# A change to a kernel

A Trainium2 kernel in raw Bass. Each change is traced through the code before it is run; then its result is given, and at the end why.

## The inputs

From the reference program:

~~~python
D_MODEL = 1024
BATCH = 1
SEQ = 256
DEPTH = 2
N_EVEN = (DEPTH + 1) // 2
N_ODD = DEPTH // 2
HEAD_DIM = 64
ATT_HEADS = D_MODEL // (2 * HEAD_DIM)
ATT_WIDTH = ATT_HEADS * HEAD_DIM
ROPE_DIM = HEAD_DIM // 4
ROPE_THETA = 500000.0
DILATED_BRANCHES = ((128, 1), (512, 4), (2048, 16))
ATT_BLOCK = 128
NEG_INF = -1e30
SSM_WIDTH = D_MODEL - ATT_WIDTH
SSM_GROUP = 16
SSM_GROUPS = SSM_WIDTH // SSM_GROUP
SSM_STATE = 64
EVEN_IN = 3 * ATT_WIDTH + SSM_WIDTH
LRU_WIDTH = D_MODEL
LRU_BLOCKS = 4
LRU_BLOCK_DIM = LRU_WIDTH // LRU_BLOCKS
CONV_WIDTH = 4
RG_C = 8.0
FFN_HIDDEN = -(-8 * D_MODEL // (3 * 256)) * 256
NORM_EPS = 1e-6
GRID_W = 64
ROPE_THETA_2 = 10000.0
Q_BLOCK = 128
EPS = 1e-6
N_MIXERS = 2
N_MEM = 256
MEM_HEADS = 4
MEM_HEAD_DIM = 128
MEM_W = MEM_HEADS * MEM_HEAD_DIM
MLA_HEADS = 8
MLA_Q_RANK = 384
MLA_KV_RANK = 256
MLA_NOPE = 128
MLA_ROPE = 64
MLA_V = 128
MLA_IN_W = MLA_Q_RANK + MLA_KV_RANK + MLA_ROPE
GQA_HEADS = 8
GQA_KV_HEADS = 2
GQA_HEAD_DIM = 128
def setup_inputs(seed=0):
    out = dict(first_inputs(seed))
    for name, value in second_inputs(seed + 1).items():
        if name != "x":
            out[name + "_2"] = value
    return out
def setup_inputs(seed=0):
    import zlib
    import numpy as np
    out = dict(_drawn_inputs(seed))
    spreads = {}
    factors = {'s5_a_re': 8.0,
     'rg_conv_b': 2.902,
     'rg_b_r': 8.0,
     'rg_b_i': 8.0,
     'mem_norm_2': 8.0,
     'norm_mix_2': 6.133,
     'memq_norm_2': 8.0,
     'memk_norm_2': 8.0,
     'mla_q_a_norm_2': 8.0,
     'mla_kv_a_norm_2': 8.0,
     'mla_q_norm_2': 8.0,
     'mla_k_norm_2': 8.0,
     'gqa_q_norm_2': 8.0,
     'gqa_k_norm_2': 8.0}
    for name, (base, spread) in spreads.items():
        noise = np.random.default_rng([zlib.crc32(name.encode()), seed]).standard_normal(out[name].shape)
        drawn = base * np.exp(spread * noise) if base else spread * noise
        out[name] = __import__('jax').numpy.asarray(drawn.astype(out[name].dtype))
    for name, factor in factors.items():
        out[name] = (out[name] * factor).astype(out[name].dtype)
    return out
~~~

## The kernel

This version passes the check below. Parts that the changes do not touch are left out, as marked.

~~~python
import numpy as np
import concourse.bass as bass
from concourse import mybir
from collections import namedtuple
from contextlib import ExitStack
F = 2816
CH = 2048
NR = 3
NW = 3
EV_OUT = (0, 2, 4, 6)
def cut(name, lead, k0, nk, cols):
    return ("mat", name, lead, k0, nk, tuple(cols))
# ... lines 13 to 63 left out
def pack(inputs, order):
    out = np.zeros((len(order), 128, CH), np.float32)
    for n, pieces in enumerate(order):
        at = 0
# ... lines 68 to 98 left out
        elif name in ("s5_a_re", "s5_a_im"):
# ... lines 100 to 122 left out
def rope_tables(dim):
    row = np.repeat(np.arange(4, dtype=np.float32), 64)
# ... lines 125 to 127 left out
    cs, sn = [], []
# ... lines 129 to 155 left out
class Tally:
    def __init__(self):
        self.n = 0
    def up(self):
        self.n += 1
# ... lines 161 to 167 stand in the diff
    lama lamd zo zt xg conv cph cpl gt tg odth odaa b4 b1 b2 b3 b8 b9 b10
    mt mhi mlo msq qpr kz vm z nz gturn gout ct cth ctl gq kv kpp kpt qpp qpt"""
Signals = namedtuple("Signals", SIGNALS)
NAMED_RSTD = """row0 p10 p11 row1 p20 p21 row2 mem0 memk0 p30 p31 row3 p40 p41 row4
    zq zk mem1 zm pe memk1 qp n0 nk0 n1 nk1 row5 row6 g3 g2 g0 g1 row7"""
RSTD = numbered(NAMED_RSTD)
HSQ = counted(("memk0", 8), ("zq", 2), ("zk", 2), ("zm", 8), ("pe", 2), ("memk1", 8), ("qp", 2), ("n0", 8), ("nk0", 8),
              ("n1", 8), ("nk1", 8), ("g3", 8), ("g2", 4), ("g0", 8), ("g1", 8))
NZ = counted(*((n, 2) for n in "memk0 zq zk zm kp memk1 qp n0 nk0 n1 nk1 g3 g2 g0 g1".split()))
ZEV = counted(*((n, 2) for n in "za zb zc z2 z0 zk0 vt0 z1 zk1 vt1 g3 g2 g0 g1".split()))
GT = counted(("memk0", 2), ("qmt", 2), ("memk1", 2), ("qt0", 2), ("kt0", 2), ("qt1", 2), ("kt1", 2),
             ("g3", 2), ("g2", 1), ("g0", 2), ("g1", 2))
SO = dict(memk0=8, zq=20, zk=22, zm=26, pe=24, memk1=8, qp=42, n0=34, nk0=8, n1=34, nk1=8, g3=26, g2=20, g0=8, g1=34)
def program(nc, A, PLAN, NCH):
    f32, f32r, i32 = mybir.dt.float32, mybir.dt.float32r, mybir.dt.int32
    ALU, ACT, AX = mybir.AluOpType, mybir.ActivationFunctionType, mybir.AxisListType
    MUL, ADD, SUB = ALU.mult, ALU.add, ALU.subtract
# ... lines 185 to 190 left out
    with top:
        S = Signals(*[top.enter_context(nc.semaphore("s_" + n)) for n in SIGNALS.split()])
# ... lines 193 to 195 left out
        X = sb("X", [128, 2, 1024])
        HTh, HTl = sb("HTh", [128, 8, 256], f32r), sb("HTl", [128, 8, 256], f32r)
# ... lines 198 to 205 left out
        RAW = sb("RAW", [128, NR, CH])
        WH, WL = sb("WH", [128, NW, CH], f32r), sb("WL", [128, NW, CH], f32r)
# ... lines 208 to 210 left out
        st = sb("st", [128, 64])
        mh = sb("mh", [128, 16])
        YG = sb("YG", [128, 2, 1024])
        JK = sb("JK", [128, 1024])
        PS = top.enter_context(nc.psum_tensor("PS", [128, 8, 512], f32))
# ... lines 216 to 267 left out
        with ExitStack() as sc:
# ... lines 269 to 271 left out
            XC = sb("XC", [128, 8, 256])
# ... lines 273 to 276 left out
            HS, MN = XC, YG
            scope.pop()
        FB[1] = ffn_buffers("ffn1")
        with ExitStack() as sc:
# ... lines 281 to 287 left out
            ZA, ZB, ZC, ZD = (sb(f"Z{i}", [128, 2, 512]) for i in range(4))
# ... lines 289 to 314 left out
        WHEN = (3, 5, 5, 5, 5, 3, 3, 3)
# ... lines 316 to 320 left out
        def turn_n(ed, t, j):
            return 4 * ed + 2 * t + j + 1
        def htlo_n(ed, t, k):
            return 16 * ed + 8 * t + k + 1
# ... lines 325 to 328 left out
        HEADS2 = [dict(parts=[(QMT[:, h, :], KM[:, 0, h, :])], v=[VM[:, 0, kt, 128 * h:128 * h + 128] for kt in range(2)],
                       banks=(4, 5), at=128 * h) for h in range(4)]
        HEADS2 += [dict(parts=[(QTn[:, h, :], KTn[:, h, :]), (QTp[:, h, :], KPT[:, :])],
                        v=[VV[:, kt, 128 * h:128 * h + 128] for kt in range(2)],
                        banks=((6, 7), (4, 5))[h // 4], at=128 * (h % 4)) for h in range(8)]
        HEADS3 = [dict(parts=[(QMg[:, h, :], KM[:, 1, h, :])], v=[VM[:, 1, kt, 128 * h:128 * h + 128] for kt in range(2)],
                       banks=(4, 5), at=128 * h) for h in range(4)]
        HEADS3 += [dict(parts=[(QTg[:, h, :], KTg[:, h // 4, :])],
                        v=[Zg[2][:, kt, 256 + 128 * (h // 4):384 + 128 * (h // 4)] for kt in range(2)],
                        banks=((6, 7), (4, 5))[h // 4], at=128 * (h % 4)) for h in range(8)]
        def pe(e):
# ... lines 340 to 343 left out
            def transp(out, src):
                p = src.shape[0]
                return e.transpose(out, src, ident[0:p, 0:p])
            def product(c, out, src, k, t, w, start, stop):
                hi, lo = src
                ts = slice(128 * t, 128 * t + 128)
                return mm3(out, hi[:, k, ts], lo[:, k, ts], WH[:, c % NW, w], WL[:, c % NW, w], start, stop)
            def four(b, src, jp, before=None):
                for j in range(2):
                    for t in range(2):
                        if before:
                            before(j, t)
# ... lines 356 to 363 stand in the diff
                        k = 4 * j + i
# ... lines 365 to 386 stand in the diff
                k = 0
                for ci, c in enumerate(cs):
                    e.wait_ge(S.lo, c + 4)
                    last = min(k + per, nkt) - 1
                    while k <= last:
                        for t in range(2):
                            if before:
                                before(k, t)
                            w = slice(off + (k % per) * N, off + (k % per + 1) * N)
                            tk = product(c, PS[:, banks[t], 0:N], src, k, t, w, k == 0, k == nkt - 1)
                        if k == last:
                            tk.then_inc(keep or S.used, 1)
                        for fn in at[k] if at and k in at else ():
                            fn()
                        k += 1
                    if hook:
# ... lines 403 to 411 stand in the diff
                for ci, c in enumerate(cs[:-2]):
                    e.wait_ge(S.lo, c + 4)
                    before(ci)
                    for t in range(2):
                        for k in (2 * ci, 2 * ci + 1):
                            tk = both(c, k, t)
                    tk.then_inc(S.used, 1)
                    if ci == 0 and behind:
                        behind()
                for t in range(2):
                    for i in range(4):
                        c = cs[n - 2 + i // 2]
# ... lines 424 to 438 stand in the diff
                def fold(g):
                    b = 4 + g % 2
# ... lines 441 to 455 left out
                wide_mm(cs[22:], ed + 1, lambda k: ydst(f, k), lambda ci: e.wait_ge(S.ylo, fold_n(f, ci)), lambda: fold(10))
# ... lines 457 to 658 left out
            rows_mm(PLAN["ev_k"], 4, 8, 512, HT, (0, 1), k_free,
                    at={0: [lambda: b_u(1)], 1: [direct_terms], 3: [lambda: c_h(0)], 5: [lambda: b_u(2)]})
            rows_mm(PLAN["ev_v"], 4, 8, 512, HT, (2, 3), v_free,
                    at={0: [lambda: c_h(1), lambda: b_u(3)], 3: [q_turn], 5: [lambda: c_h(2)], 6: [k_turn]})
# ... lines 663 to 714 left out
            wide_mm(PLAN["od_out"], 3, lambda k: (YAh, YAl, k), lambda ci: e.wait_ge(S.b10, ci + 1),
                    free0=lambda: e.wait_ge(S.vm, 2))
            gain_turn(KZ, "memk0", (6, 7))
            ffn(1, 3, lambda: e.wait_ge(S.gout, GT["memk0"] + 2))
            def c_turn(ks, b):
                for i, k in enumerate(ks):
                    for t in range(2):
# ... lines 722 to 725 left out
                        src = ZA[:, t, 128 * k:128 * k + 128] if k < 3 else ZB[:, t, 128 * (k - 3):128 * (k - 3) + 128]
# ... lines 727 to 821 left out
            gain_turn(Zg[2], "g2", (2, 3), tiles=2)
            def fill3(h):
                if h == 0:
                    rows_mm(PLAN["gqa1"], 4, 8, 512, HT, (6, 7), evacuated("g0"))
                elif h == 3:
                    gain_turn(Zg[0], "g0", (2, 3), lambda jp: e.wait_ge(S.ptd, 12 + 3 - jp))
                elif h == 4:
                    gain_turn(Zg[1], "g1", (2, 3), lambda jp: e.wait_ge(S.ptd, 12 + 4) if jp else e.wait_ge(S.gout, GT["g0"] + 1))
            def ready3(h):
                if h == 0:
                    e.wait_ge(S.gout, GT["g3"] + 2)
                elif h == 4:
                    e.wait_ge(S.gout, GT["g0"] + 2)
                elif h == 8:
                    e.wait_ge(S.gout, GT["g1"] + 2)
            def tfree3(h):
                if h == 0:
                    e.wait_ge(S.gout, GT["g2"] + 1)
                elif h == 1:
                    e.wait_ge(S.z, ZEV["g2"] + 2)
                elif h == 3:
                    e.wait_ge(S.gout, GT["g0"] + 2)
                elif h == 4:
                    e.wait_ge(S.gout, GT["g1"] + 2)
            def pvfree3(h):
                if h == 4:
                    e.wait_ge(S.z, ZEV["g1"] + 2)
            attention(20, HEADS3, P3, PT3, Y3, ready3, fill3, tfree3, pvfree3)
            wide_mm(PLAN["out1"], 7, lambda k: (YAh, YAl, k), lambda ci: e.wait_ge(S.ol, 11 + ci) if ci < 4 else None)
            ffn(3, 7)
        def act(e):
# ... lines 853 to 865 stand in the diff
            GAINS = (("norm_mix_pre", 0), ("norm_ffn_pre", 0), ("norm_mix_pre", 8), ("norm_ffn_pre", 8),
                     ("norm_mix_2", 0), ("norm_ffn_2", 0), ("norm_mix_2", 8), ("norm_ffn_2", 8))
            def turn(ed, t, then=None):
                name, gi = GAINS[ed]
                ts = slice(128 * t, 128 * t + 128)
                for j in range(2):
                    e.wait_ge(S.turn, turn_n(ed, t, j))
                    for i in range(4):
                        k = 4 * j + i
                        tk = copy(HTh[:, k, ts], PS[:, 4 + 2 * t + j, 128 * i:128 * i + 128], col(name, gi + k))
# ... lines 876 to 894 stand in the diff
                row_squares(ed)
                feed(cs[0])
# ... lines 897 to 902 left out
            def wide_mm(cs, ed, behind=None, after=()):
                post = 1 <= ed <= 4
                for ci, c in enumerate(cs[:-2]):
                    if ci == 0 and behind:
                        behind()
                    feed(c)
                    if ci < len(after):
                        after[ci]()
# ... lines 911 to 922 stand in the diff
                def tanh(g):
                    p = FPAIRS[g % 3]
                    e.wait_ge(S.used, cs[2 * g + 1] + 1)
                    if g == 0:
                        e.wait_ge(S.rsx, f + 1)
                    for t in range(2):
                        if g > 1:
                            e.wait_ge(S.sg, gt_n(f, g - 2, t))
                        e.activation(TH[:, g % 2, t, :], PS[:, p[t], 0:256], ACT.Tanh, scale=st[:, 4 + t:5 + t]).then_inc(S.th, 1)
# ... lines 932 to 942 left out
                wide_mm(cs[22:], ed + 1, lambda: fold(10))
            def head_squares(name, zs, nh, d):
# ... lines 945 to 958 stand in the diff
            def gain_turn(name, dst, gain, bks, tiles=4):
                for jp in range(tiles // 2):
                    e.wait_ge(S.gturn, GT[name] + jp + 1)
                    copy(dst(2 * jp), pair(bks[jp]), gain).then_inc(S.gout, 1)
            def mem_hi(i):
                for j in range(4):
                    e.wait_ge(S.mt, 4 * i + j + 1)
                    for k in (2 * j, 2 * j + 1):
                        tk = copy(HTh[:, k, :], PS[:, 4 + j, 256 * (k % 2):256 * (k % 2) + 256], col("mem_norm_2", k))
                    tk.then_inc(S.mhi, 1)
            def mem_squares(i):
# ... lines 970 to 976 stand in the diff
            def mem_v(i, bks):
                for t in range(2):
                    copy(VM[:, i, t, :], PS[:, bks[t], :], st[:, 16 + t:17 + t]).then_inc(S.vm, 1)
# ... lines 980 to 982 left out
            e.wait_ge(S.fills, 1)
            copy(st[:, 62:64], mh[:, 0:2])
# ... lines 985 to 995 left out
            def angles(q):
# ... lines 997 to 1005 left out
                if q == 0:
                    e.wait_ge(S.fills, 3)
# ... lines 1008 to 1082 left out
            def attention0():
                for h in range(10):
                    if h < 8:
                        for t in range(2):
# ... lines 1087 to 1090 left out
                            e.activation(P0[:, h % 2, t, 0:n], SM0[:, h % 2, t, 0:n], ACT.Exp, bias=M0[:, h, t:t + 1], scale=-1.0,
                                         accum_out=den0[:, t, h:h + 1]).then_inc(S.ex, 1)
                    if 0 <= h - 1 < 8:
                        dst, src = PT0[:, (h - 1) % 2, :, :].rearrange("p t k -> p (t k)"), PS[:, 2 + (h - 1) % 2, :]
# ... lines 1095 to 1202 left out
            def mem_norm():
# ... lines 1204 to 1282 left out
            def attention(base, heads, P, M, den, fill):
                def scores(h):
# ... lines 1285 to 1287 left out
                    for t in range(2):
                        e.activation(P[:, h % 2, t, :], PS[:, h % 2, 256 * t:256 * t + 256], ACT.Exp, bias=M[:, h, t:t + 1],
                                     accum_out=den[:, t, h:h + 1]).then_inc(S.ex, 1)
# ... lines 1291 to 1327 left out
            e.wait_ge(S.hsq, HSQ["g3"] + 8)
# ... lines 1329 to 1333 left out
            e.wait_ge(S.hsq, HSQ["g2"] + 4)
            head_norm("g0", two(Zg[0]), 4, 128, "g0")
            def fill3(h):
# ... lines 1337 to 1339 left out
                elif h == 1:
                    feed(PLAN["gqa1"][1])
                    e.wait_ge(S.hsq, HSQ["g0"] + 8)
                    head_norm("g1", two(Zg[1]), 4, 128, "g1")
                elif h == 3:
                    gain_turn("g0", lambda j: QTg[:, j:j + 2, :], gqg[:, 1:2], (2, 3))
                elif h == 4:
                    gain_turn("g1", lambda j: QTg[:, 4 + j:6 + j, :], gqg[:, 1:2], (2, 3))
            attention(20, HEADS3, P3, M3, den3, fill3)
            wide_mm(PLAN["out1"], 7)
            ffn(3, 7)
            for t in range(2):
                e.wait_ge(S.x, x_n(8, t, 1))
                e.dma_start(A["out"][128 * t:128 * t + 128, 512:1024], X[:, t, 512:1024]).then_inc(S.c_o1, 16)
            e.wait_ge(S.c_o1, 32)
        def dve(e):
            n_split = [1]
# ... lines 1357 to 1367 stand in the diff
                    return e.tensor_tensor(out, src, hi.bitcast(f32), SUB)
                return e.scalar_tensor_tensor(out, src, gain, hi.bitcast(f32), MUL, SUB)
            GAINS = (("norm_mix_pre", 0), ("norm_ffn_pre", 0), ("norm_mix_pre", 8), ("norm_ffn_pre", 8),
                     ("norm_mix_2", 0), ("norm_ffn_2", 0), ("norm_mix_2", 8), ("norm_ffn_2", 8))
            def turn(ed, t, then=None):
                name, gi = GAINS[ed]
                ts = slice(128 * t, 128 * t + 128)
                for j in range(2):
                    e.wait_ge(S.hthi, turn_n(ed, t, j))
                    for i in range(4):
                        k = 4 * j + i
# ... lines 1379 to 1410 stand in the diff
                    feed(c)
                    if hook:
                        hook(ci)
            def wide_mm(cs, ed, behind=None, after=()):
                for ci, c in enumerate(cs[:-2]):
                    if ci == 0 and behind:
                        behind()
                    feed(c)
                    if ci < len(after):
# ... lines 1420 to 1429 stand in the diff
            def ffn(f, ed):
                cs = PLAN[FFNS[f]]
                TH, SG, AN = FB[f][2:]
                def gate(g):
                    p = FPAIRS[g % 3]
                    for t in range(2):
                        e.wait_ge(S.th, gt_n(f, g, t))
                        e.scalar_tensor_tensor(SG[:, g % 2, t, :], TH[:, g % 2, t, :], 1.0, PS[:, p[t], 0:256], ADD, MUL).then_inc(S.sg, 1)
# ... lines 1438 to 1447 left out
                e.wait_ge(S.rs, RSTD[f"row{ed}"])
                e.tensor_tensor(st[:, 6:8], st[:, 2:4], st[:, 2:4], MUL)
                e.tensor_scalar(st[:, 4:6], st[:, 2:4], 0.5, None, MUL).then_inc(S.rsx, 1)
# ... lines 1451 to 1456 left out
                wide_mm(cs[22:], ed + 1, lambda: fold(10))
            def mem_lo(i):
                for j in range(4):
# ... lines 1460 to 1472 stand in the diff
                    zv = z.rearrange("p (h d) -> p h d", d=d)
                    r = st[:, SO[name] + nh * n:SO[name] + nh * n + nh]
                    e.tensor_tensor(zv, zv, r.unsqueeze(2).to_broadcast([128, nh, d]), MUL).then_inc(S.nz, 1)
            def reduce_2pi(x, n):
                k = pd.n
                e.tensor_scalar(n, x, 1.0 / TWO_PI, MAGIC, MUL, ADD).then_inc(S.pd, pd.up())
                e.wait_ge(S.pd, pd.n)
                e.tensor_scalar(n, n, MAGIC, None, SUB).then_inc(S.pd, pd.up())
                for cc in (C1, C2, C3):
                    e.wait_ge(S.pd, pd.n)
                    e.scalar_tensor_tensor(x, n, -cc, x, MUL, ADD).then_inc(S.pd, pd.up())
# ... lines 1484 to 1506 left out
            e.wait_ge(S.pd, PD["g1"])
# ... lines 1508 to 1562 left out
            def table(q):
# ... lines 1564 to 1567 left out
                e.scalar_tensor_tensor(TN[:, :, :], Sn, MAGIC, C, SUB, SUB).then_inc(S.nr, 1)
# ... lines 1569 to 1571 left out
            def skip(q):
                two = lambda a: a.rearrange("p (t two) -> p two t", two=2)
                e.wait_ge(S.ch, q + 1)
                e.scalar_tensor_tensor(two(yq[:, q, :]), two(uT[:, q, :]), col("s5_d", q),
                                       PS[:, 7, 0:256].rearrange("p (two t) -> p two t", two=2), MUL, ADD).then_inc(S.ssm, 1)
            def rotate(q):
# ... lines 1578 to 1589 left out
                for r in range(2):
                    e.tensor_tensor(Gq[:, r, :, :], Gq[:, r, :, :], T2[:, 1 - r, :, :], SUB).then_inc(S.dv, dv.up())
                rotated[q] = dv.n
            def scan(q):
# ... lines 1594 to 1597 left out
                for r in range(2):
                    e.tensor_tensor_scan(flat(Gq[:, r, :, :]), flat(RT[:, 4 * q:4 * q + 4, :]), flat(Gq[:, r, :, :]), 0.0, MUL, ADD).then_inc(S.dv, dv.up())
                if q:
                    e.wait_ge(S.ch, q)
                e.wait_ge(S.dv, dv.n)
# ... lines 1603 to 1609 stand in the diff
            table(0)
            late_c()
# ... lines 1612 to 1643 left out
            def attention0():
# ... lines 1645 to 1654 left out
                for h in range(9):
                    step(h)
                    if h < 8:
                        for t in range(2):
# ... lines 1659 to 1663 left out
                            e.tensor_tensor_reduce(out=SM0[:, h % 2, t, 0:n], in0=PS[:, h % 2, 256 * t:256 * t + n], in1=cbias[:, t, 0:n],
                                                   scale=-1.0, scalar=3e38, op0=ADD, op1=ALU.min, accum_out=M0[:, h, t:t + 1]).then_inc(S.mx, 1)
# ... lines 1666 to 1736 left out
            e.tensor_scalar(L(3), L(2), 1.0 / 19, 1.0 / 17, MUL, ADD).then_inc(S.dv, dv.up())
            for m in (15, 13, 11, 9, 7, 5, 3, 1):
# ... lines 1739 to 1741 left out
                e.tensor_scalar(L(3), L(3), 1.0 / m, None, ADD).then_inc(S.dv, dv.up())
# ... lines 1743 to 1746 left out
            e.scalar_tensor_tensor(L(3), L(3), 2.0, L(4), MUL, ADD).then_inc(S.dv, dv.up())
# ... lines 1748 to 1766 left out
            feed(PLAN["rg1"][0])
            zeroed.append(gates_root(1))
# ... lines 1769 to 1777 stand in the diff
                for i, k in enumerate(ks):
# ... lines 1779 to 1785 stand in the diff
                    e.tensor_scalar(Z[:, t, 0:d], Z[:, t, 0:d], st[:, at:at + 1], None, MUL).then_inc(S.nz, 1)
            def rope_table(dst, tb, gr, d):
# ... lines 1788 to 1794 left out
            def rope(name, z, nh, d, t, tg, RP, RQ):
# ... lines 1796 to 1798 left out
                e.tensor_tensor(RP[:, 0:nh, :], zv, tg[:, 0, t, :].unsqueeze(1).to_broadcast([128, nh, d]), MUL).then_inc(S.dv, dv.up())
                for ax in range(2):
                    for f in range(2):
# ... lines 1802 to 1807 stand in the diff
                r = st[:, SO[name] + nh * t:SO[name] + nh * t + nh]
                e.wait_ge(S.rs, RSTD[name])
                e.wait_ge(S.dv, dv.n)
                e.tensor_tensor(zv, zv, r.unsqueeze(2).to_broadcast([128, nh, d]), MUL).then_inc(S.nz, 1)
            two = lambda Z: [Z[:, t, :] for t in range(2)]
            edge_mm(PLAN["mla_a"], 4)
            feed(PLAN["mla_a"][1])
# ... lines 1815 to 1821 stand in the diff
            table0 = dv.n
            rope_table(tg[:, 1, :, :, :], tb, GR[:, 1, :], 64)
# ... lines 1824 to 1828 left out
            feed(PLAN["mla_c"][0])
            mem_lo(1)
# ... lines 1831 to 1860 stand in the diff
            def attention(base, heads, M, den, PT, Y, fill):
                for h in range(14):
                    if h < 12:
                        e.wait_ge(S.qk, base + h + 1)
                        e.tensor_reduce(M[:, h, :], PS[:, h % 2, :].rearrange("p (t k) -> p t k", t=2), AX.X, ALU.max,
# ... lines 1866 to 1872 left out
                    if h >= 2 and (h - 2) % 4 == 3:
                        g = (h - 2) // 4
                        n0 = 2 + 2 * ((base - 8) // 4 + g)
                        bk = heads[4 * g]["banks"]
                        divide(0, slice(4 * g, 4 * g + 4), Y, den, bk, (0, 0), 512, 128, 2 * (base + 4 * g + 4), base + 4 * g + 4, n0 if g else 0)
# ... lines 1878 to 1888 stand in the diff
            attention(8, HEADS2, M2, den2, PT2, Y2, fill2)
            wide_mm(PLAN["out0"], 5)
# ... lines 1891 to 1895 left out
            e.wait_ge(S.c_gr, 32)
            for i in range(2):
# ... lines 1898 to 1913 stand in the diff
                if h == 0:
# ... lines 1915 to 1930 stand in the diff
            def mem_rows():
                for t in range(2):
                    e.dma_start(MN[:, t, :], A["mem"][128 * t:128 * t + 128, :]).then_inc(S.c_mem, 16)
            e.memset(mh[:, :], -0.5).then_inc(S.fills, 1)
            e.wait_ge(S.fills, 1)
            e.memset(hp[:, 0:1], TWO_PI / 4).then_inc(S.fills, 1)
            e.memset(hp[:, 1:2], MAGIC).then_inc(S.fills, 1)
            e.wait_ge(S.pd, PD["R2"])
            for q in range(4):
                e.tensor_copy(RT[:, 4 * q:4 * q + 4, :].rearrange("p (b h) t -> p b h t", b=2),
# ... lines 1941 to 1947 stand in the diff
            e.tensor_tensor(CFe[:, 0, :, :], CFo[:, 0, :, :], ar, MUL).then_inc(S.pp, 1)
            e.tensor_tensor(CP_[:, :, :], CFo[:, 1, :, :], ai, MUL).then_inc(S.pp, 1)
            e.wait_ge(S.pp, PP["e2"])
            e.tensor_tensor(CFe[:, 0, :, :], CFe[:, 0, :, :], CP_[:, :, :], ADD).then_inc(S.pp, 1)
# ... lines 1952 to 1954 left out
            e.tensor_tensor(CFe[:, 1, :, :], CFe[:, 1, :, :], CQ_[:, :, :], SUB).then_inc(S.pp, 1)
            ropes = Tally()
            e.wait_ge(S.pa, PA["rope"])
            for n, Z in enumerate((Qn, Kn)):
                for t in range(2):
# ... lines 1960 to 1970 left out
                    e.tensor_tensor(zv[:, :, 0:8], RA[:, :, 0:8], RB[:, :, 8:16], SUB).then_inc(S.ropes, ropes.up())
                    e.wait_ge(S.ropes, ropes.n)
                    tk = e.tensor_tensor(zv[:, :, 8:16], RA[:, :, 8:16], RB[:, :, 0:8], ADD)
                    if t:
                        tk.then_inc(S.rope, 1)
                    else:
# ... lines 1977 to 2025 stand in the diff
                    e.wait_ge(S.lo, c + 1)
                e.dma_start(RAW[:, c % NR, :], A["w"][c]).then_inc((S.w0, S.w1, S.w2)[c % NR], 16)
            e.dma_start(X[:, 0, :], A["x"][0:128, :]).then_inc(S.c_x0, 16)
            e.dma_start(ident[:, :], A["tab"][:, 0:128]).then_inc(S.c_id, 16)
            e.dma_start(RAW[:, 0, 0:512], A["w"][0, :, 0:512]).then_inc(S.w0a, 16)
            e.dma_start(RAW[:, 0, 512:1024], A["w"][0, :, 512:1024]).then_inc(S.w0b, 16)
            e.dma_start(RAW[:, 0, 1024:1536], A["w"][0, :, 1024:1536]).then_inc(S.w0c, 16)
            e.dma_start(RAW[:, 0, 1536:2048], A["w"][0, :, 1536:2048]).then_inc(S.w0d, 16)
            weights(1)
            e.dma_start(X[:, 1, :], A["x"][128:256, :]).then_inc(S.c_x1, 16)
# ... lines 2036 to 2043 left out
            for t in range(2):
                e.wait_ge(S.x, x_n(8, t, 0))
                e.dma_start(A["out"][128 * t:128 * t + 128, 0:512], X[:, t, 0:512]).then_inc(S.c_o0, 16)
# ... lines 2047 to 2067 left out
    PLAN, order = plan()
# ... lines 2069 to 2088 left out
~~~

## The check

Each version is built for the chip and then run in the instruction-level simulator with its race detector on. The run must end, and the outputs must be finite and agree with the reference within bounds. A version can fail by a data race, a semaphore race, a deadlock, NaN or inf, wrong values, a read of memory that it has not written, or a refusal by the build. The simulator fills memory that was never written with NaN and refuses most reads of bytes that still belong to an earlier tile. The race detector takes semaphore waits and drains, with what follows from them, as order. Queue order serves between TensorE's matmuls and transposes, except in the row-tile case below; on another engine it does not order a compute instruction's write after an earlier compute instruction's read, whatever the distance. It also counts as data races, when nothing orders them, two engines on one PSUM bank and 32-partition quadrant, reads included; two matmuls from different row tiles of one tiling mode into one bank and quadrant; and two Pool instructions in which different Q7 cores both read or both write the same 16 partitions, the cores being counted from each operand's start partition. A wait on an engine's compute instruction covers its earlier compute instructions. Most reads of SBUF or PSUM bytes last written under another tensor's name are refused, padding included.

## Change 1, to the kernel above

~~~diff
--- before.py
+++ after.py
@@ -161,7 +161,7 @@
         return 1
 SIGNALS = """w0 w1 w2 hi lo used
     c_c c_id c_x0 c_x1 c_p c_i c_t c_B c_C c_m c_S c_bc c_tb c_gr c_mem c_o0 c_o1
-    fills half turn hthi htlo x yg sq ssum var rs rowsq hsq
+    fills half turn hthi htlo x yg sq var rs hi2 rowsq hsq
     rsx th sg an fold yhi ylo
     w0a w0b w0c w0d pa pd pp rt rtz dv ev pairs uq rope ropes bhalf bu ang sab trig nr bread bet bbe k0p k0 ch w ssm gy gh gl
     qk mx ex tp pta ptd pv yt ytp oh ol glua glud
@@ -356,8 +356,8 @@
                         o = j * 256 + t * 128
                         tk = transp(PS[:, b, o:o + 128], src[:, t, 128 * (2 * jp + j):128 * (2 * jp + j) + 128])
                 return tk
-            def turn(ed, t):
-                for j in range(2):
+            def turn(ed, t, halves=(0, 1)):
+                for j in halves:
                     if ed:
                         e.wait_ge(S.x, x_n(ed, t, j))
                     for i in range(4):
@@ -365,22 +365,31 @@
                         tk = transp(PS[:, 4 + 2 * t + j, 128 * i:128 * i + 128], X[:, t, 128 * k:128 * k + 128])
                     tk.then_inc(S.turn, 1)
             def edge_mm(cs, per, N, banks, ed, free1=None):
+                def edge_product(c, t, k, w):
+                    ts = slice(128 * t, 128 * t + 128)
+                    out = PS[:, banks[t], 0:N]
+                    if k % 4 == 0:
+                        e.wait_ge(S.hthi, turn_n(ed, t, k // 4))
+                    e.matmul(out, HTh[:, k, ts], WH[:, c % NW, w], start=k == 0, stop=False)
+                    e.matmul(out, HTh[:, k, ts], WL[:, c % NW, w], start=False, stop=False)
+                    e.wait_ge(S.htlo, htlo_n(ed, t, k))
+                    return e.matmul(out, HTl[:, k, ts], WH[:, c % NW, w], start=False, stop=k == 7)
                 for k in range(8):
                     c, w = cs[k // per], slice((k % per) * N, (k % per + 1) * N)
                     if c == 0:
                         e.wait_ge(S.lo, k + 1)
                     elif k % per == 0:
                         e.wait_ge(S.lo, c + 4)
-                    e.wait_ge(S.htlo, htlo_n(ed, 0, k))
-                    product(c, PS[:, banks[0], 0:N], (HTh, HTl), k, 0, w, k == 0, k == 7)
+                    edge_product(c, 0, k, w)
                     if k == WHEN[ed]:
                         if free1:
                             free1()
-                        turn(ed, 1)
+                        turn(ed, 1, (0,))
+                    elif k == WHEN[ed] + 1:
+                        turn(ed, 1, (1,))
                 for k in range(8):
                     c, w = cs[k // per], slice((k % per) * N, (k % per + 1) * N)
-                    e.wait_ge(S.htlo, htlo_n(ed, 1, k))
-                    tk = product(c, PS[:, banks[1], 0:N], (HTh, HTl), k, 1, w, k == 0, k == 7)
+                    tk = edge_product(c, 1, k, w)
                     if k % per == per - 1:
                         tk.then_inc(S.used, 1)
             def rows_mm(cs, per, nkt, N, src, banks, before=None, hook=None, off=0, keep=None, at=None):
@@ -403,9 +412,15 @@
                         hook(ci)
             def wide_mm(cs, ed, src_of, before, behind=None, free0=None):
                 n = len(cs)
-                def both(c, k, t):
+                def next_turn():
+                    if free0:
+                        free0()
+                    turn(ed, 0)
+                def both(c, k, t, between=None):
                     hi, lo, j = src_of(k)
                     for half in range(2):
+                        if half and between:
+                            between()
                         o = (k % 2) * 1024 + half * 512
                         tk = product(c, PS[:, 2 * t + half, :], (hi, lo), j, t, slice(o, o + 512), k == 0, k == 2 * n - 1)
                     return tk
@@ -424,15 +439,11 @@
                         if t == 0 and i % 2 == 0:
                             e.wait_ge(S.lo, c + 4)
                             before(n - 2 + i // 2)
-                        tk = both(c, 2 * n - 4 + i, t)
+                        tk = both(c, 2 * n - 4 + i, t, next_turn if t == 1 and i == 3 and ed < 8 else None)
                         if t == 0 and i == 3:
                             tk.then_inc(S.half, 1)
                         if t == 1 and i % 2:
                             tk.then_inc(S.used, 1)
-                if ed < 8:
-                    if free0:
-                        free0()
-                    turn(ed, 0)
             def ffn(f, ed, free1=None):
                 cs = PLAN[FFNS[f]]
                 AN = FB[f][4]
@@ -853,13 +864,17 @@
             n_split = [1]
             def split_hi(c, w=slice(0, CH)):
                 e.activation(WH[:, c % NW, w], RAW[:, c % NR, w], ACT.Copy).then_inc(S.hi, 1)
-            def feed(c):
+            def feed(c, ed=0):
                 while n_split[0] <= min(c + NW, NCH - 1):
                     n = n_split[0]
                     e.wait_ge((S.w0, S.w1, S.w2)[n % NR], 16 * ((n - 1) // NR + 1))
                     if n >= NW:
                         e.wait_ge(S.used, n - NW + 1)
-                    split_hi(n)
+                    if ed:
+                        e.activation(WH[:, n % NW, 0:1024], RAW[:, n % NR, 0:1024], ACT.Copy).then_inc(S.hi2, 1)
+                        split_hi(n, slice(1024, CH))
+                    else:
+                        split_hi(n)
                     n_split[0] = n + 1
             def copy(out, src, scale=1.0):
                 return e.activation(out, src, ACT.Copy, scale=scale)
@@ -876,19 +891,19 @@
                     tk.then_inc(S.hthi, 1)
                     if then:
                         then(j)
+            def squares(out, src, n, total):
+                return e.activation(out, src, ACT.Square, scale=n ** -0.5, accum_out=total)
             def row_squares(ed):
                 for t in range(2):
                     if t:
                         e.wait_ge(S.rowsq, 2 * ed + 1)
-                    e.activation(JK[:, :], X[:, t, :], ACT.Square, accum_out=st[:, 2 + t:3 + t]).then_inc(S.rowsq, 1)
+                    squares(JK[:, :], X[:, t, :], 1024, st[:, 2 + t:3 + t]).then_inc(S.rowsq, 1)
             def post_squares(ed, t):
                 if ed == 3 and t == 0:
                     e.wait_ge(S.hsq, HSQ["memk0"] + 8)
-                for hf in range(2):
-                    if t:
-                        e.wait_ge(S.sq, 4 * (ed - 1) + hf + 1)
-                    e.activation(JK[:, 512 * hf:512 * hf + 512], PS[:, 2 * t + hf, :], ACT.Square,
-                                 accum_out=st[:, 60 + 2 * t + hf:61 + 2 * t + hf]).then_inc(S.sq, 1)
+                if t:
+                    e.wait_ge(S.sq, 2 * (ed - 1) + 1)
+                squares(JK[:, :].rearrange("p (a b) -> p a b", a=2), PS[:, 2 * t:2 * t + 2, :], 1024, st[:, t:t + 1]).then_inc(S.sq, 1)
             def edge_mm(cs, ed):
                 turn(ed, 1)
                 feed(cs[0] - 1)
@@ -911,12 +926,13 @@
                 if post:
                     e.wait_ge(S.half, ed)
                     post_squares(ed, 0)
-                feed(cs[-2])
+                feed(cs[-2], ed if ed < 8 else 0)
+                def second(j):
+                    if post and j == 0:
+                        e.wait_ge(S.used, cs[-1] + 1)
+                        post_squares(ed, 1)
                 if ed < 8:
-                    turn(ed, 0)
-                if post:
-                    e.wait_ge(S.used, cs[-1] + 1)
-                    post_squares(ed, 1)
+                    turn(ed, 0, second)
             def ffn(f, ed):
                 cs = PLAN[FFNS[f]]
                 TH = FB[f][2]
@@ -945,14 +961,14 @@
                 n0 = HSQ[name]
                 if nh > 4:
                     for n, z in enumerate(zs):
-                        e.activation(JK[:, 512 * n:512 * n + nh * d], z, ACT.Square).then_inc(S.hsq, 1)
+                        e.activation(JK[:, 512 * n:512 * n + nh * d], z, ACT.Square, scale=d ** -0.5).then_inc(S.hsq, 1)
                     return
                 for n, z in enumerate(zs):
                     if n:
                         e.wait_ge(S.hsq, n0 + nh * n)
                     for i in range(nh):
-                        e.activation(JK[:, d * i:d * i + d], z[:, d * i:d * i + d], ACT.Square,
-                                     accum_out=st[:, SO[name] + nh * n + i:SO[name] + nh * n + i + 1]).then_inc(S.hsq, 1)
+                        at = SO[name] + nh * n + i
+                        squares(JK[:, d * i:d * i + d], z[:, d * i:d * i + d], d, st[:, at:at + 1]).then_inc(S.hsq, 1)
             def evac(banks, dst, sem, n=512, scaled=True):
                 for t in range(2):
                     copy(dst[:, t, 0:n], PS[:, banks[t], 0:n], st[:, 2 + t:3 + t] if scaled else 1.0).then_inc(sem, 1)
@@ -970,7 +986,7 @@
                 for t in range(2):
                     if t:
                         e.wait_ge(S.msq, 2 * i + 1)
-                    e.activation(JK[:, :], MN[:, t, :], ACT.Square, accum_out=st[:, 16 + t:17 + t]).then_inc(S.msq, 1)
+                    squares(JK[:, :], MN[:, t, :], 1024, st[:, 16 + t:17 + t]).then_inc(S.msq, 1)
             def mem_k(i, bks, kz):
                 for t in range(2):
                     copy(kz[:, t, :], PS[:, bks[t], :], st[:, 16 + t:17 + t]).then_inc(S.kz, 1)
@@ -1357,11 +1373,14 @@
             dv = Tally()
             def split_lo(c, w=slice(0, CH)):
                 e.tensor_tensor(WL[:, c % NW, w], RAW[:, c % NR, w], WH[:, c % NW, w].bitcast(f32), SUB).then_inc(S.lo, 1)
-            def feed(c):
+            def feed(c, ed=0):
                 while n_split[0] <= min(c + NW, NCH - 1):
                     n = n_split[0]
+                    if ed:
+                        e.wait_ge(S.hi2, ed)
+                        e.tensor_tensor(WL[:, n % NW, 0:1024], RAW[:, n % NR, 0:1024], WH[:, n % NW, 0:1024].bitcast(f32), SUB)
                     e.wait_ge(S.hi, n + 4)
-                    split_lo(n)
+                    split_lo(n, slice(1024, CH) if ed else slice(0, CH))
                     n_split[0] = n + 1
             def rest(out, src, hi, gain=None):
                 if gain is None:
@@ -1379,32 +1398,24 @@
                         rest(HTl[:, k, ts], PS[:, 4 + 2 * t + j, 128 * i:128 * i + 128], HTh[:, k, ts], col(name, gi + k)).then_inc(S.htlo, 1)
                     if then:
                         then(j)
-            def variance(name, out, ss, n):
-                e.tensor_scalar(out, ss, 1.0 / n, 1e-6, MUL, ADD).then_inc(S.var, 1)
-            def row_var(ed):
-                e.wait_ge(S.rowsq, 2 * ed + 2)
-                variance(f"row{ed}", st[:, 2:4], st[:, 2:4], 1024)
             def add(ed, t):
-                if not 1 <= ed <= 4:
-                    for hf in range(2):
-                        x = X[:, t, 512 * hf:512 * hf + 512]
-                        e.tensor_tensor(x, PS[:, 2 * t + hf, :], x, ADD).then_inc(S.x, 1)
-                    return
+                for hf in range(2):
+                    x = X[:, t, 512 * hf:512 * hf + 512]
+                    e.tensor_tensor(x, PS[:, 2 * t + hf, :], x, ADD).then_inc(S.x, 1)
+            def post_gain(ed, t):
+                e.wait_ge(S.sq, 2 * (ed - 1) + t + 1)
                 for hf in range(2):
                     cs = slice(512 * hf, 512 * hf + 512)
-                    e.wait_ge(S.sq, 4 * (ed - 1) + 2 * t + hf + 1)
                     e.tensor_tensor(YG[:, t, cs], PS[:, 2 * t + hf, :], BC[:, cs], MUL).then_inc(S.yg, 1)
-                e.tensor_tensor(st[:, t:t + 1], st[:, 60 + 2 * t:61 + 2 * t], st[:, 61 + 2 * t:62 + 2 * t], ADD).then_inc(S.ssum, 1)
-                e.wait_ge(S.ssum, 2 * (ed - 1) + t + 1)
-                variance(f"p{ed}{t}", st[:, t:t + 1], st[:, t:t + 1], 1024)
+            def post_add(ed, t):
                 e.wait_ge(S.rs, RSTD[f"p{ed}{t}"])
                 for hf in range(2):
                     x = X[:, t, 512 * hf:512 * hf + 512]
+                    e.wait_ge(S.yg, 4 * (ed - 1) + 2 * t + hf + 1)
                     e.scalar_tensor_tensor(x, YG[:, t, 512 * hf:512 * hf + 512], st[:, t:t + 1], x, MUL, ADD).then_inc(S.x, 1)
             def edge_mm(cs, ed):
                 turn(ed, 1)
                 feed(cs[0] - 1)
-                row_var(ed)
                 feed(cs[0])
             def rows_mm(cs, hook=None):
                 for ci, c in enumerate(cs):
@@ -1420,10 +1431,16 @@
                         after[ci]()
                 if ed <= 4:
                     e.wait_ge(S.c_bc, 16 * ed)
+                    post_gain(ed, 0)
+                    post_add(ed, 0)
+                    feed(cs[-2], ed)
+                    turn(ed, 0, lambda j: post_gain(ed, 1) if j == 0 else None)
+                    post_add(ed, 1)
+                    return
                 e.wait_ge(S.half, ed)
                 add(ed, 0)
-                feed(cs[-2])
                 if ed < 8:
+                    feed(cs[-2], ed)
                     turn(ed, 0)
                 e.wait_ge(S.used, cs[-1] + 1)
                 add(ed, 1)
@@ -1460,13 +1477,6 @@
                     e.wait_ge(S.mhi, 4 * i + j + 1)
                     for k in (2 * j, 2 * j + 1):
                         rest(HTl[:, k, :], PS[:, 4 + j, 256 * (k % 2):256 * (k % 2) + 256], HTh[:, k, :], col("mem_norm_2", k)).then_inc(S.mlo, 1)
-            def mem_var(i):
-                e.wait_ge(S.msq, 2 * i + 2)
-                variance(f"mem{i}", st[:, 16:18], st[:, 16:18], 1024)
-            def head_var(name, nh, d):
-                e.wait_ge(S.hsq, HSQ[name] + 2 * nh)
-                s = st[:, SO[name]:SO[name] + 2 * nh]
-                variance(name, s, s, d)
             def scaled(name, zs, nh, d):
                 e.wait_ge(S.rs, RSTD[name])
                 for n, z in enumerate(zs):
@@ -1603,7 +1613,6 @@
                 e.tensor_tensor(W[:, 0:2, :, :], Gq, cosT[:, q % 2, :, :].unsqueeze(1).to_broadcast([128, 2, 4, 128]), MUL).then_inc(S.w, 1)
                 e.tensor_tensor(W[:, 2:4, :, :], Gq, SX[:, q % 2, :, :, :], MUL).then_inc(S.w, 1)
             rotated = {}
-            row_var(0)
             feed(PLAN["ev_u"][0] - 1)
             late_b()
             feed(PLAN["ev_u"][0])
@@ -1769,9 +1778,8 @@
             rows_mm(PLAN["mem00"])
             rows_mm(PLAN["mem01"], lambda ci: gates_out(1, zeroed[1]) if ci == 0 else None)
             def mem_norm():
-                head_var("memk0", 4, 128)
                 scaled("memk0", [KZ[:, t, :] for t in range(2)], 4, 128)
-            wide_mm(PLAN["od_out"], 3, after=(lambda: mem_var(0), mem_norm))
+            wide_mm(PLAN["od_out"], 3, after=(lambda: None, mem_norm))
             ffn(1, 3)
             def c_lo(n, ks, b):
                 e.wait_ge(S.cth, n)
@@ -1779,7 +1787,6 @@
                     gain = col("mla_q_a_norm_2", k) if k < 3 else col("mla_kv_a_norm_2", k - 3)
                     rest(CTl[:, k, :], PS[:, b, 256 * i:256 * i + 256], CTh[:, k, :], gain).then_inc(S.ctl, 1)
             def c_norm(name, Z, d):
-                head_var(name, 1, d)
                 e.wait_ge(S.rs, RSTD[name])
                 for t in range(2):
                     at = SO[name] + t
@@ -1802,6 +1809,7 @@
                         a, b = 2 * q * ax + q * f, 2 * q * ax + q * (1 - f)
                         e.tensor_tensor(RQ[:, 0:nh, a:a + q], zv[:, :, b:b + q],
                                         tg[:, 1, t, a:a + q].unsqueeze(1).to_broadcast([128, nh, q]), MUL).then_inc(S.dv, dv.up())
+                e.wait_ge(S.hsq, HSQ[name] + (2 if nh > 4 else 2 * nh))
                 e.wait_ge(S.dv, dv.n)
                 e.tensor_tensor(zv, RP[:, 0:nh, :], RQ[:, 0:nh, :], ADD).then_inc(S.dv, dv.up())
                 roped[0] = dv.n
@@ -1815,7 +1823,6 @@
             c_norm("zq", ZA, 384)
             feed(PLAN["mla_b"][0])
             c_norm("zk", ZB, 256)
-            mem_var(1)
             e.wait_ge(S.c_tb, 16)
             e.wait_ge(S.c_gr, 16)
             rope_table(tg[:, 0, :, :, :], tb, GR[:, 0, :], 64)
@@ -1831,30 +1838,23 @@
             feed(PLAN["mla_c"][1])
             c_lo(1, (0, 1), 2)
             c_lo(2, (2, 3), 3)
-            head_var("zm", 4, 128)
-            head_var("pe", 1, 64)
             scaled("zm", two(ZC), 4, 128)
             for t in range(2):
                 rope("pe", ZA[:, t, 384:448], 1, 64, t, tg[:, 1, :, :, :], RP, RQ)
             feed(PLAN["mem10"][0])
             c_lo(3, (4,), 4)
             feed(PLAN["mem10"][1])
-            head_var("memk1", 4, 128)
             feed(PLAN["qb2"][0])
             for n in range(2):
                 e.wait_ge(S.hsq, HSQ["qp"] + n + 1)
                 e.tensor_reduce(st[:, 42 + 8 * n:50 + 8 * n], JK[:, 512 * n:512 * n + 512].rearrange("p (h d) -> p h d", d=64),
                                 AX.X, ADD).then_inc(S.qpr, 1)
-            e.wait_ge(S.qpr, 2)
-            variance("qp", st[:, 42:58], st[:, 42:58], 64)
             scaled("memk1", two(ZD), 4, 128)
             for t in range(2):
                 rope("qp", ZB[:, t, :], 8, 64, t, tg[:, 0, :, :, :], RP, RQ)
             feed(PLAN["mem11"][0])
             feed(PLAN["mem11"][1])
             feed(PLAN["qb0"][0])
-            head_var("n0", 4, 128)
-            head_var("nk0", 4, 128)
             scaled("n0", two(ZA), 4, 128)
             scaled("nk0", two(ZC), 4, 128)
             feed(PLAN["kvb0"][0])
@@ -1878,11 +1878,8 @@
                         for jp in range(2):
                             attn_lo(n0 + jp + 1, bk[jp], (8, 0, 4)[g] + 2 * jp)
             def fill2(h):
-                if h == 1:
-                    head_var("n1", 4, 128)
-                elif h == 2:
+                if h == 2:
                     scaled("n1", two(ZB), 4, 128)
-                    head_var("nk1", 4, 128)
                 elif h == 3:
                     feed(PLAN["kvb1"][0])
                     scaled("nk1", two(ZD), 4, 128)
@@ -1898,16 +1895,13 @@
                 rope_table(tgg[:, i, :, :, :], tbg, GRg[:, i, :], 128)
             roped[0] = dv.n
             feed(PLAN["gqa3"][1])
-            head_var("g3", 4, 128)
             scaled("g3", two(Zg[3]), 4, 128)
             feed(PLAN["gqa2"][0])
             feed(PLAN["gqa2"][1])
-            head_var("g2", 2, 128)
             for t in range(2):
                 rope("g2", Zg[2][:, t, 0:256], 2, 128, t, tgg[:, 1, :, :, :], RPg, RQg)
             feed(PLAN["gqa0"][0])
             feed(PLAN["gqa0"][1])
-            head_var("g0", 4, 128)
             for t in range(2):
                 rope("g0", Zg[0][:, t, :], 4, 128, t, tgg[:, 0, :, :, :], RPg, RQg)
             def fill3(h):
@@ -1915,16 +1909,31 @@
                     feed(PLAN["gqa1"][0])
                 elif h == 1:
                     feed(PLAN["gqa1"][1])
-                    head_var("g1", 4, 128)
                 elif h in (2, 3):
                     rope("g1", Zg[1][:, h - 2, :], 4, 128, h - 2, tgg[:, 0, :, :, :], RPg, RQg)
             attention(20, HEADS3, M3, den3, PT3, Y3, fill3)
             wide_mm(PLAN["out1"], 7)
             ffn(3, 7)
         def pool(e):
-            def power(name, at, n=1):
+            def rsqrt(name, at, n):
+                e.tensor_scalar(st[:, at:at + n], st[:, at:at + n], 1e-6, None, ADD).then_inc(S.var, 1)
                 e.wait_ge(S.var, RSTD[name])
                 e.tensor_tensor(st[:, at:at + n], st[:, at:at + n], mh[:, 0:n], ALU.pow).then_inc(S.rs, 1)
+            def row_rsqrt(ed):
+                e.wait_ge(S.rowsq, 2 * ed + 2)
+                rsqrt(f"row{ed}", 2, 2)
+            def post_rsqrt(ed, t):
+                e.wait_ge(S.sq, 2 * (ed - 1) + t + 1)
+                rsqrt(f"p{ed}{t}", t, 1)
+            def mem_rsqrt(i):
+                e.wait_ge(S.msq, 2 * i + 2)
+                rsqrt(f"mem{i}", 16, 2)
+            def head_rsqrt(name, n):
+                if name == "qp":
+                    e.wait_ge(S.qpr, 2)
+                else:
+                    e.wait_ge(S.hsq, HSQ[name] + n)
+                rsqrt(name, SO[name], n)
             def gain_row(i, ed):
                 e.wait_ge(S.x, x_n(ed, 1, 1))
                 e.dma_start(BC[:, :], A["rows"][:, 1024 * i:1024 * i + 1024]).then_inc(S.c_bc, 16)
@@ -1941,7 +1950,7 @@
                               R2[:, 4 * q:4 * q + 4].rearrange("p (h b) -> p b h", h=2).unsqueeze(3).to_broadcast([128, 2, 2, 128])).then_inc(S.rt, 1)
             e.wait_ge(S.rt, 4)
             e.memset(RT[:, :, 0:1], 0.0).then_inc(S.rtz, 1)
-            power("row0", 2, 2)
+            row_rsqrt(0)
             e.wait_ge(S.pd, PD["CF"])
             wide16 = lambda a: a.unsqueeze(2).to_broadcast([128, 16, 32])
             ar, ai = wide16(ARE), wide16(SN)
@@ -1977,49 +1986,49 @@
                         tk.then_inc(S.ropes, ropes.up())
             e.wait_ge(S.k0p, 1)
             e.dma_start(BC[:, :], A["rows"][:, 0:1024]).then_inc(S.c_bc, 16)
-            power("p10", 0)
-            power("p11", 1)
+            post_rsqrt(1, 0)
+            post_rsqrt(1, 1)
             gain_row(2, 1)
-            power("row1", 2, 2)
-            power("p20", 0)
-            power("p21", 1)
+            row_rsqrt(1)
+            post_rsqrt(2, 0)
+            post_rsqrt(2, 1)
             gain_row(1, 2)
             mem_rows()
-            power("row2", 2, 2)
-            power("mem0", 16, 2)
-            power("memk0", SO["memk0"], 8)
-            power("p30", 0)
-            power("p31", 1)
+            row_rsqrt(2)
+            mem_rsqrt(0)
+            head_rsqrt("memk0", 8)
+            post_rsqrt(3, 0)
+            post_rsqrt(3, 1)
             gain_row(3, 3)
-            power("row3", 2, 2)
-            power("p40", 0)
-            power("p41", 1)
+            row_rsqrt(3)
+            post_rsqrt(4, 0)
+            post_rsqrt(4, 1)
             e.wait_ge(S.x, x_n(4, 1, 1))
             e.dma_start(tb[:, :, :, :], A["tab2"][:, 0:256].rearrange("p (c t d) -> p c t d", c=2, t=2)).then_inc(S.c_tb, 16)
             e.dma_start(GR[:, :, :], A["rows"][:, 4096:4224].rearrange("p (a d) -> p a d", a=2)).then_inc(S.c_gr, 16)
             mem_rows()
-            power("row4", 2, 2)
-            power("zq", SO["zq"], 2)
-            power("zk", SO["zk"], 2)
-            power("mem1", 16, 2)
-            power("zm", SO["zm"], 8)
-            power("pe", SO["pe"], 2)
-            power("memk1", SO["memk1"], 8)
-            power("qp", SO["qp"], 16)
-            power("n0", SO["n0"], 8)
-            power("nk0", SO["nk0"], 8)
-            power("n1", SO["n1"], 8)
-            power("nk1", SO["nk1"], 8)
-            power("row5", 2, 2)
+            row_rsqrt(4)
+            head_rsqrt("zq", 2)
+            head_rsqrt("zk", 2)
+            mem_rsqrt(1)
+            head_rsqrt("zm", 8)
+            head_rsqrt("pe", 2)
+            head_rsqrt("memk1", 8)
+            head_rsqrt("qp", 16)
+            head_rsqrt("n0", 8)
+            head_rsqrt("nk0", 8)
+            head_rsqrt("n1", 8)
+            head_rsqrt("nk1", 8)
+            row_rsqrt(5)
             e.wait_ge(S.x, x_n(6, 1, 1))
             e.dma_start(tbg[:, :, :, :], A["tab2"][:, 256:768].rearrange("p (c t d) -> p c t d", c=2, t=2)).then_inc(S.c_tb, 16)
             e.dma_start(GRg[:, :, :], A["rows"][:, 4224:4480].rearrange("p (a d) -> p a d", a=2)).then_inc(S.c_gr, 16)
-            power("row6", 2, 2)
-            power("g3", SO["g3"], 8)
-            power("g2", SO["g2"], 4)
-            power("g0", SO["g0"], 8)
-            power("g1", SO["g1"], 8)
-            power("row7", 2, 2)
+            row_rsqrt(6)
+            head_rsqrt("g3", 8)
+            head_rsqrt("g2", 4)
+            head_rsqrt("g0", 8)
+            head_rsqrt("g1", 8)
+            row_rsqrt(7)
         def sync(e):
             def weights(c):
                 if c >= NR:
~~~

### Trace

1. Hunks in diff order.
   - SIGNALS: `ssum` goes, `hi2` comes.
   - PE `turn` takes `halves`. `edge_mm` issues three matmuls per k with separate `hthi` and `htlo` waits, and turns of t=1 fall at k=WHEN and WHEN+1 (banks 6, 7).
   - PE `wide_mm`: `turn(ed, 0)` (banks 4, 5) moves between the two halves of the last product.
   - ACT: `feed(c, ed)` splits one chunk in two parts (`hi2`, `hi`). `squares` scales by n^-0.5. `post_squares` is one instruction over two banks into `st[:, t]`, and t=1 moves into `turn`.
   - DVE: `feed` mirrors the split. `variance`, `row_var`, `mem_var` and `head_var` go. `add` splits into `post_gain` and `post_add`. `rope` gains an `hsq` wait.
   - Pool: `power` becomes `rsqrt`, with the eps add and direct waits on `rowsq`, `sq`, `msq`, `hsq`, `qpr`.

2. Does `var` still match RSTD? Only Pool increments it now. Its calls run row0, p10, p11, row1, p20, p21, row2, mem0, memk0, p30, p31, row3, p40, p41, row4, zq, zk, mem1, zm, pe, memk1, qp, n0, nk0, n1, nk1, row5, row6, g3, g2, g0, g1, row7. That is NAMED_RSTD exactly, so at row0 the wait is 1, at memk0 9, and at row7 the last number. The wait between add and pow orders the in-place pair. `mh[:, 0:n]` reaches n=16 for qp, its full width.

3. Arithmetic: a square with scale n^-0.5 gives x²/n, and its sum plus 1e-6 is the old variance. For qp the scale is 64^-0.5 and the DVE reduce still sums. Equal.

4. Post path. `sq` is now two per ed: ed=1 gives 1, 2 and ed=4 gives 7, 8. `post_gain` waits 2(ed-1)+t+1, Pool the same. ACT t=1 waits 2(ed-1)+1 before rewriting JK. `yg` stays four per ed; `post_add` waits 4(ed-1)+2t+hf+1, so t=1, hf=1 at ed=4 waits 16. The two-bank read is allowed: the Trainium skill's "Advanced Engine Details and Errata" says one instruction may read several PSUM banks. ACT and DVE never share a bank, since DVE waits `sq` first, and PE finished banks 0, 1 at `half` and 2, 3 at `used`.

5. Does the middle turn deadlock? PE has issued the t=0 products with `half` and the i=1 `used` before `next_turn`. DVE needs `sq` for t=0 and Pool's `rs`, both fed by `half`, then gives x for t=0. ACT's `feed(cs[-2], ed)` needs used = cs[-2]+1, already given. ACT turns j=0, then waits used = cs[-1]+1, which PE reaches after one more product without a wait. DVE's j=0 callback waits that `sq`, then j=1 proceeds. Nothing closes a cycle.

6. Is the source of the last product overwritten by the early turn? The remaining product reads t=1 columns 128:256; the turn for t=0 writes HTh and HTl columns 0:128. Even an alias to HT would not overlap. Closed.

7. `hi2`: after `feed(cs[-3])` n_split is cs[-2]+3, so the call with ed splits one chunk, and seven calls give 1 to 7, matching `wait_ge(S.hi2, ed)`. ACT's `used` wait covers the reuse of WL. The single `lo` comes after both DVE halves and holds back the RAW reload. At ed=8 everything is already split, so the skipped DVE feed loses nothing.

8. `edge_product`: k=0 waits hthi 4ed+2t+1 and k=4 waits one more. HTl is read only after its own `htlo`. PE has itself waited x for that t, so the output banks' former readers are done. WHEN+1 is at most 6, so both halves of the turn are issued before the t=1 loop.

9. YG is also MN. The DMA for mem0 follows x(2,1,1). `post_gain(3, 0)` waits sq 5, which ACT issues after `mem_squares(0)`; the memk0 wait sits in `post_squares(3, 0)`. PE's reads are covered by `mem_lo`. Closed.

10. Removed `head_var` calls: each waited for `hsq`, and that wait also showed that ACT's evacuation into Z had finished. `scaled` and `c_norm` wait `rs` before touching Z, which follows from Pool's `hsq` wait. Closed for them.

11. `rope` is different. Its first operation is `e.tensor_tensor(RP[:, 0:nh, :], zv, tg...)` and then four RQ products read `zv`. The new `e.wait_ge(S.hsq, HSQ[name] + ...)` stands after them, before the ADD that writes `zv`. What orders the reads after ACT's writes?
   - pe: ZA was already waited for through zq.
   - qp: DVE waited hsq qp+1 and qp+2 for its reduce. Both close.

12. g2: before, `head_var("g2", 2, 128)` waited HSQ["g2"]+4. Now DVE runs `scaled("g3")`, `feed(PLAN["gqa2"][0])`, `feed(PLAN["gqa2"][1])`, then reads `Zg[2][:, t, 0:256]`. The g3 wait is older than g2's evacuation. The feed waits only `hi` of a chunk that ACT splits once PE has used gqa2's last chunk. ACT's printed pattern is `feed(PLAN["gqa1"][1])` and later `head_norm("g1", two(Zg[1]), ...)`, which does not show where the evacuation stands against the split. No printed DVE wait names ACT's evacuation of Zg[2]; the `hi` wait covers it only if the evacuation comes before the split.

13. Three lines at the head of `rope` are left out and unchanged. The body needs `q`, `zv` and some use of `roped[0]`, which would fill them; ZEV has no entry for pe or qp, so a wait by name would not fit all callers. The printed lines do not show that a wait covers these reads, and the omitted ones leave some doubt.

14. Forecast: counters, banks and progress hold. The weak place is DVE reading Zg[2], then Zg[0], in `rope` while ACT may still be writing them, with the only `hsq` wait behind the reads. It would show as an unordered SBUF write and read ahead of any comparison of values. A hidden wait in `rope` is what could make it pass.

Verdict before the run: it fails with a data race (chance of passing: 33 in 100).

### Result

The version passed the check. It also gave the right result on a Trainium2 chip.

## Why change 1 passed

A near version failed with a data race:

~~~text
RaceCondition: Single-core race (core 0)
WRITE(Z0) without proper synchronization with prior op READ(Z0) which is Activation instruction #498, but this WRITE is only synchronized with Activation instructions through #497.
Prior Instruction I-1657 : ACT Activation wait:S[s_z]>=2 out=[dt.float32@JK_set:[[1024, 128], [1, 64]], dt.float32@st_set+24:[[64, 128], [1, 1]]] in=[dt.float32@Z0_set+384:[[1024, 128], [1, 64]], 0, 0.125, 0] func=ActivationFunctionType.Square  update:S[s_hsq]++1
[cut]
~~~

From that version to this one:

~~~diff
--- before.py
+++ after.py
@@ -1810,4 +1810,5 @@
                         e.tensor_tensor(RQ[:, 0:nh, a:a + q], zv[:, :, b:b + q],
                                         tg[:, 1, t, a:a + q].unsqueeze(1).to_broadcast([128, nh, q]), MUL).then_inc(S.dv, dv.up())
+                e.wait_ge(S.hsq, HSQ[name] + (2 if nh > 4 else 2 * nh))
                 e.wait_ge(S.dv, dv.n)
                 e.tensor_tensor(zv, RP[:, 0:nh, :], RQ[:, 0:nh, :], ADD).then_inc(S.dv, dv.up())
~~~

`rope` writes its input in place: `e.tensor_tensor(zv, RP[:, 0:nh, :], RQ[:, 0:nh, :], ADD)`. ACT's `head_squares` reads the same bytes. Before the change, `head_var` waited on `hsq` ahead of `rope` for pe, g2, g0 and g1 and so ordered that read before the write. The change removes it; for qp the `hsq` waits before the reduce remain. The `e.wait_ge(S.rs, RSTD[name])` inside `rope` comes only after the ADD, so it cannot help.

The new `e.wait_ge(S.hsq, HSQ[name] + (2 if nh > 4 else 2 * nh))` restores the order. It waits for 2 at pe, 2 at qp, 4 at g2 and 8 at g0 and g1, equal to the HSQ counts.

The near version lacks only this line. Its message names a WRITE of Z0 against ACT's Square of `Z0_set+384`, width 64, scale 0.125, total at `st_set+24`. That is `pe`, t=0: `ZA[:, t, 384:448]`, 64^-0.5, `SO` 24. The writer is not named; the ADD is the likely one. That WRITE was ordered only through Activation #497, one short of that Square.

The rule, from the check's statement and the message, is that a write must be ordered after another engine's earlier read. The Trainium skill's "The Big Picture" also calls unsynchronised access a real hazard. The near version on a chip: not run.

The trace in hindsight. Step 11 is true for the reads it asks about, but incomplete. It noted that the new wait stands "before the ADD that writes `zv`", yet asked only "what orders the reads after ACT's writes?". It closed `pe` with "ZA was already waited for through zq". That covers the evacuation, while the `pe` squares come later on ACT. Asking which ACT instruction still reads `zv` when the ADD writes it would have shown `head_squares`, and that the wait sits where the first write needs it; RP and RQ products only read `zv`, which the squares also only read.

Steps 12 and 13 then took the lack of a shown cover for the Zg[2] and Zg[0] reads as a likely race, and step 14 forecast it. The passing run reports no such race; the printed lines do not show which wait orders those reads. Step 8 was also too broad: PE's `turn` waits on `S.x` only `if ed:`, so at edge 0 that reason does not apply.

To carry over. When a removed helper held a wait before an in-place operation, list separately the other engine's writes before the first read and its reads before the first write, and place each wait against the instruction that needs it.
